# A change to a kernel

A Trainium2 kernel in raw Bass. Each change is traced through the code before it is run; then its result is given, and at the end why.

## The inputs

From the reference program:

~~~python
D_MODEL = 1024
BATCH = 1
SEQ = 512
DEPTH = 1
MEM_LEN = 256
HEAD_DIM = 64
A_HEADS = 8
A_KV_HEADS = 2
A_HALF_WIN = 128
B_HEADS = 8
B_BRANCHES = ((128, 1), (512, 4), (2048, 16))
MIX_WIDTH = (A_HEADS + B_HEADS) * HEAD_DIM
IN_SIZES = (A_HEADS * HEAD_DIM, A_KV_HEADS * HEAD_DIM, A_KV_HEADS * HEAD_DIM,
            B_HEADS * HEAD_DIM, B_HEADS * HEAD_DIM, B_HEADS * HEAD_DIM)
N_BUCKETS = 32
MAX_DISTANCE = 1024
X_HEADS = 4
X_HEAD_DIM = D_MODEL // X_HEADS
N_GROUPS = 4
EXPERTS_PER_GROUP = 8
TOP_K = 2
D_EXPERT = 512
ALPHA = (2.0 * DEPTH) ** 0.25
BETA = (8.0 * DEPTH) ** -0.25
LN_EPS = 1e-5
NEG = -1e30
kernel_name = "hybrid_dilated_window_moe_encoder"
~~~

The reference program's inputs, by name, type and shape:

~~~text
x: float32 [1, 512, 1024]
mem: float32 [1, 256, 1024]
ln_in_g: float32 [1024]
ln_in_b: float32 [1024]
w_in: float32 [1, 1024, 2304]
rel_bias: float32 [32, 16]
sink_a: float32 [1, 8]
norm_a_g: float32 [1, 512]
norm_b_g: float32 [1, 512]
w_out: float32 [1, 1024, 1024]
ln1_g: float32 [1, 1024]
ln1_b: float32 [1, 1024]
xq: float32 [1, 1024, 1024]
xkv: float32 [1, 1024, 2048]
xo: float32 [1, 1024, 1024]
ln2_g: float32 [1, 1024]
ln2_b: float32 [1, 1024]
w_group: float32 [1, 1024, 4]
b_group: float32 [1, 4]
w_router: float32 [1, 1024, 32]
b_router: float32 [1, 32]
w_gate: float32 [1, 4, 8, 1024, 512]
w_up: float32 [1, 4, 8, 1024, 512]
w_down: float32 [1, 4, 8, 512, 1024]
ln3_g: float32 [1, 1024]
ln3_b: float32 [1, 1024]
~~~

## The kernel

This version passes the check below. Parts that the changes do not touch are left out, as marked.

~~~python
from contextlib import ExitStack
import concourse.bass as bass
from concourse import mybir
F32 = mybir.dt.float32
F32R = mybir.dt.float32r
BF16 = mybir.dt.bfloat16
I32 = mybir.dt.int32
U32 = mybir.dt.uint32
ALU = mybir.AluOpType
ACT = mybir.ActivationFunctionType
AX = mybir.AxisListType.X
P = 128
D = 1024
KC = D // P
SEQ = 512
NT = SEQ // P
MEM = 256
MT = MEM // P
HD = 64
XH, XD = 4, 256
NG, EG = 4, 8
NE = NG * EG
FE = 512
FC = FE // P
# ... lines 25 to 28 left out
HALF = 64
UNIT = 4096
LEVELS = SEQ // P
COLS = (LEVELS + 1) * NE
# ... lines 33 to 40 stand in the diff
        ("xo", 1, "DD", None), ("h2T", 4, "AD", None)]
JOBS, EVAC, BANK, _ring = {}, "", [], 0
# ... lines 43 to 48 left out
def job_of(name, i):
    return JOBS[name][i]
def evacs(engine, job):
    return sum(letter in (engine, "B") for letter in EVAC[:job + 1])
SLABS = ["xk0", "xk1", "xv0", "xv1", "qa", "kava", "qb", "kb", "vb", "wo0", "wo1", "xq0", "xq1", "xo0", "xo1"]
LAST = dict(xk0=job_of("xk", 3), xk1=job_of("xk", 7), xv0=job_of("xv", 1), xv1=job_of("xv", 3), qa=job_of("qa", 3),
            kava=job_of("va", 0), qb=job_of("qb", 3), kb=job_of("kb", 3), vb=job_of("vb", 3), wo0=job_of("mix", 3),
# ... lines 56 to 65 left out
        return list(range(NT))
    return [k for k in (tile - 1, tile, tile + 1) if 0 <= k < NT]
# ... lines 68 to 74 stand in the diff
    slab_src = {"xk0": wk(xkv, 0, 512), "xk1": wk(xkv, 512, 1024), "xv0": wk(xkv, 1024, 1536),
                "xv1": wk(xkv, 1536, 2048), "qa": wk(w_in, 0, 512), "kava": wk(w_in, 512, 768),
# ... lines 77 to 82 left out
    with ExitStack() as ctx:
        def sb(name, shape, dt=F32):
            return ctx.enter_context(nc.sbuf_tensor(name, shape, dt))
        def sem(name):
            return ctx.enter_context(nc.semaphore(name))
        PS = ctx.enter_context(nc.psum_tensor("PS", [P, 8, 512], F32))
        arena = -(-nc.sbuf_base // 32) * 32
        units = sb("units", [P, 6 * UNIT])
        R2 = sb("R2", [P, 4096])
        Q = sb("Q", [P, 9216])
# ... lines 93 to 100 left out
        aT_lo = parts("aT_lo", 5 * UNIT, UNIT)[:, :].rearrange("p (k s) -> p k s", k=KC)
# ... lines 102 to 104 left out
        H = sb("H", [P, NT, D])
        aT_hi = parts("aT_hi", 6 * UNIT, 4096)[:, :].rearrange("p (k s) -> p k s", k=KC)
        h2T = R2[:, :].rearrange("p (k s) -> p k s", k=KC)
        Y = R2[:, :].rearrange("p (t f) -> p t f", t=NT)
# ... lines 109 to 114 left out
        va = Q[:, 2560:3072].rearrange("p (t f) -> p t f", t=NT)
# ... lines 116 to 121 left out
        XKV = sb("XKV", [P, 4096])
        xkT = XKV[:, 0:2048].rearrange("p (k s) -> p k s", k=KC)
        xv = XKV[:, 2048:4096].rearrange("p (t f) -> p t f", t=MT)
# ... lines 125 to 127 left out
        XW = sb("XW", [P, 3072])
        toep_a = lambda s: XW[:, s * 3 * P:(s + 1) * 3 * P]
        onehot = XW[0:32, 0:1024]
        maskrow = XW[0:16, 1024:2048]
        biasrow = XW[0:16, 2048:3072]
        xprob = lambda h: (XW[:, 0:1024] if h % 2 == 0 else lnG[:, :]).rearrange("p (t m) -> p t m", t=NT)
        xprobT = XW[:, 1024:3072].rearrange("p (b m s) -> p b m s", b=2, m=MT)
        ident = sb("ident", [P, P])
        relb = sb("relb", [32, 16])
# ... lines 137 to 146 left out
        ssq = sb("ssq", [P, 8])
        rms = sb("rms", [P, 8])
# ... lines 149 to 161 stand in the diff
        posJ = XW[:, 0:NT * COLS].rearrange("p (t c) -> p t c", t=NT)
        rankJ = XW[:, 640:640 + NT * COLS].rearrange("p (t c) -> p t c", t=NT)
# ... lines 164 to 167 left out
        tmp = XW[:, 1584:1712].rearrange("p (t c) -> p t c", t=NT)
        first = XW[:, 1712:1840].rearrange("p (t c) -> p t c", t=NT)
        second = XW[:, 1840:1968].rearrange("p (t c) -> p t c", t=NT)
        small = XW[:, 1968:2016].rearrange("p (n t) -> p n t", t=NT)
        countJ = XW[0:1, 2048:2048 + COLS].bitcast(I32)
# ... lines 173 to 179 left out
        iota_s = sb("iota_s", [P, P], BF16)
        before = sb("before", [P, P], BF16)
# ... lines 182 to 188 stand in the diff
        mem_in = [sem(f"mem_in{t}") for t in range(MT)]
        x_in = [sem(f"x_in{t}") for t in range(NT)]
        lng_in = [sem(f"lng_in{i}") for i in range(4)]
        slab_in = [sem(f"slab_in{i}") for i in range(STAGES)]
# ... lines 193 to 196 left out
        job_done = sem("job_done")
        evac_act = sem("evac_act")
        evac_dve = sem("evac_dve")
# ... lines 200 to 202 left out
        var_ok, rstd_ok, h_ok = map(sem, ["var_ok", "rstd_ok", "h_ok"])
# ... lines 204 to 208 left out
        xpt_act, xpt_dve, xpv_done, xo_act, xo_dve = map(sem, ["xpt_act", "xpt_dve", "xpv_done", "xo_act", "xo_dve"])
        dve_chain, pool_chain, act_chain = map(sem, ["dve_chain", "pool_chain", "act_chain"])
        out_done = sem("out_done")
        router_in = sem("router_in")
# ... lines 213 to 228 stand in the diff
        def waits_evac(eng, job):
            eng.wait_ge(evac_act, evacs("A", job))
# ... lines 231 to 236 stand in the diff
            return ap.rearrange("p (t s) -> p t s", s=P)[:, :, ::-1]
        def tiles(ap):
# ... lines 239 to 253 left out
        def _(sp):
            for t in range(MT):
                sp.dma_start(memR[:, t, :], mem[0, P * t:P * t + P, :]).then_inc(mem_in[t], 16)
            def load_slab(s):
                i = SLABS.index(s)
                if i >= STAGES:
                    sp.wait_ge(job_done, LAST[SLABS[i - STAGES]] + 1)
                if s == "xq0":
                    sp.wait_ge(pv_done, 64)
                if s == "kava":
                    sp.dma_start(slab(s)[:, :, 0:256], slab_src[s]).then_inc(slab_in[i % STAGES], 16)
                elif i == 0:
                    for c in range(PIECES):
                        sp.dma_start(piece(slab(s), s, c), piece(slab_src[s], s, c)).then_inc(first_in[c], 16)
                else:
                    sp.dma_start(slab(s), slab_src[s]).then_inc(slab_in[i % STAGES], 16)
            load_slab("xk0")
            load_slab("xk1")
            for t in range(NT):
                sp.dma_start(H[:, t, :], x[0, P * t:P * t + P, :]).then_inc(x_in[t], 16)
# ... lines 274 to 288 stand in the diff
            sp.wait_ge(job_done, job_of("vb", 3) + 1)
            for q in range(8):
# ... lines 291 to 334 left out
        def _(pool):
            chain = [0]
            def link(ins):
                chain[0] += 1
                ins.then_inc(pool_chain, 1)
                pool.wait_ge(pool_chain, chain[0])
# ... lines 341 to 353 left out
            def layer_rstd(n):
                t = n % NT
                pool.wait_ge(var_ok, n + 1)
                link(nc.gpsimd.tensor_scalar(rstd[:, t:t + 1], meanvar[:, t, 1:2], EPS, None, ALU.add))
                nc.gpsimd.tensor_tensor(rstd[:, t:t + 1], rstd[:, t:t + 1], half_neg[:, 0:1], ALU.pow).then_inc(rstd_ok, 1)
            def split_lo(name):
                i = SLABS.index(name)
                for c in range(PIECES):
                    pool.wait_ge(hi_ok, PIECES * i + c + 1)
                    nc.gpsimd.tensor_tensor(piece(slab_lo(i), name, c), piece(slab(name), name, c),
                                            piece(slab_hi(i), name, c).bitcast(F32), ALU.subtract).then_inc(lo_pool, 1)
# ... lines 365 to 367 left out
            for g in range(2):
                pool.wait_ge(ssq_ok, NT * (g + 1))
# ... lines 370 to 406 stand in the diff
                        pool.wait_ge(yd_ok[s], p * 2 + (u + 1))
                    pool.sem_inc(pool_turn, 1)
                    with pool.If(now > HALF):
                        scatter(u, P)
                    with pool.Else():
                        scatter(u, HALF)
# ... lines 413 to 420 stand in the diff
        @block.scalar
        def _(act):
            act.dma_start(relb[:, :], rel_bias).then_inc(table_in, 16)
            act.dma_start(onehot, bucket_onehot).then_inc(table_in, 16)
# ... lines 425 to 434 left out
            def split_hi(name):
                i = SLABS.index(name)
                if i:
                    act.wait_ge(slab_in[i % STAGES], landings(name))
                if i >= 2:
                    act.wait_ge(job_done, LAST[SLABS[i - 2]] + 1)
                for c in range(PIECES):
                    if i == 0:
                        act.wait_ge(first_in[c], 16)
                    if name in ("wo0", "wo1"):
                        for k in range(2 * c, 2 * c + 2):
                            last = nc.scalar.activation(slab_hi(i)[:, k, :], slab(name)[:, k, :], ACT.Copy,
                                                        scale=gains[:, k:k + 1])
                    else:
                        last = nc.scalar.activation(piece(slab_hi(i), name, c), piece(slab(name), name, c), ACT.Copy)
                    last.then_inc(hi_ok, 1)
            def tile_hi(name, i, dst, backwards=False):
                job = job_of(name, i)
                act.wait_ge(job_done, job + 1)
                nc.scalar.activation(half_tile(dst, i, backwards), PS[:, BANK[job], :].rearrange("p (c s) -> p c s", c=4),
                                     ACT.Copy).then_inc(evac_act, 1)
            for i in range(4):
                tile_hi("memT", i, memT_hi)
            split_hi("xk0")
            for i in my_jobs("xk"):
# ... lines 460 to 470 stand in the diff
                    split_hi("kava")
            split_hi("qb")
            act.wait_ge(job_done, job_of("ka", 0) + 1)
# ... lines 474 to 479 left out
                job_copy(job_of("qb", i), flipped(qbT[:, i, :]), tiles(PS[:, BANK[job_of("qb", i)], :]), -HD ** -0.5)
# ... lines 481 to 537 left out
            def exps(h):
                for u in (2 * h, 2 * h + 1):
# ... lines 540 to 542 left out
                    for i in range(2):
                        nc.scalar.activation(xprob(h)[:, 2 * (u % 2) + i, :], PS[:, u % 4, 256 * i:256 * i + 256], ACT.Exp,
                                             bias=xnmax[:, 2 * u + i:2 * u + i + 1], scale=-1.0,
# ... lines 546 to 564 left out
            load_norm(2, ln2_g, ln2_b)
            act.dma_start(router_w[:, :, 0:NG], w_group[0].rearrange("(k p) n -> p k n", p=P)).then_inc(router_in, 16)
# ... lines 567 to 576 stand in the diff
            act.wait_ge(gexp_in, 2)
# ... lines 578 to 588 stand in the diff
                    def y_left(s):
                        act.wait_ge(down_done[s], p * 2 + (u + 1))
                        nc.scalar.activation(yrow(u)[HALF * s:HALF * s + HALF, 0:512], PS[0:HALF, 5 + s, :],
                                             ACT.Copy).then_inc(ya_ok[s], 1)
                    silu_of(0)
                    with act.If(n > HALF):
# ... lines 595 to 603 stand in the diff
                    with act.If(n > HALF):
                        y_left(1)
                    with act.Else():
                        act.sem_inc(ya_ok[1], 1)
# ... lines 608 to 611 left out
        def _(dve):
            chain = [0]
            def link(ins):
                chain[0] += 1
                ins.then_inc(dve_chain, 1)
                dve.wait_ge(dve_chain, chain[0])
# ... lines 618 to 633 left out
            def norm_apply(n):
                t = n % NT
                dve.wait_ge(var_ok, n + 1)
                dve.wait_ge(lng_in[n // NT], 32)
                link(nc.vector.scalar_tensor_tensor(H[:, t, :], H[:, t, :], meanvar[:, t, 0:1], lnG[:, :],
                                                    ALU.subtract, ALU.mult))
                dve.wait_ge(rstd_ok, n + 1)
                nc.vector.scalar_tensor_tensor(H[:, t, :], H[:, t, :], rstd[:, t:t + 1], lnB[:, :],
                                               ALU.mult, ALU.add).then_inc(h_ok, 1)
            def split_lo(name):
                i = SLABS.index(name)
                for c in range(PIECES):
                    dve.wait_ge(hi_ok, PIECES * i + c + 1)
                    if name in ("wo0", "wo1"):
                        for k in range(2 * c, 2 * c + 2):
                            last = nc.vector.scalar_tensor_tensor(slab_lo(i)[:, k, :], slab(name)[:, k, :], gains[:, k:k + 1],
                                                                  slab_hi(i)[:, k, :].bitcast(F32), ALU.mult, ALU.subtract)
                    else:
                        last = nc.vector.tensor_tensor(piece(slab_lo(i), name, c), piece(slab(name), name, c),
                                                       piece(slab_hi(i), name, c).bitcast(F32), ALU.subtract)
                    last.then_inc(lo_dve, 1)
            def tile_lo(name, i, hi, lo, backwards=False):
                job = job_of(name, i)
                dve.wait_ge(job_done, job + 1)
                dve.wait_ge(evac_act, evacs("A", job))
                nc.vector.tensor_tensor(half_tile(lo, i, backwards), PS[:, BANK[job], :].rearrange("p (c s) -> p c s", c=4),
                                        half_tile(hi, i, backwards).bitcast(F32), ALU.subtract).then_inc(evac_dve, 1)
# ... lines 661 to 672 stand in the diff
                    split_lo("xk1")
                if i == 3:
                    for t in range(NT):
                        norm_stats(t)
                if i == 5:
                    norm_apply(0)
# ... lines 679 to 692 stand in the diff
                    split_lo("kava")
            split_lo("qb")
            job_copy(job_of("va", 0), va.rearrange("p t f -> p (t f)"), PS[:, BANK[job_of("va", 0)], :])
            for i in my_jobs("qb"):
                job_copy(job_of("qb", i), flipped(qbT[:, i, :]), tiles(PS[:, BANK[job_of("qb", i)], :]), -HD ** -0.5)
# ... lines 698 to 707 left out
            for m in range(34):
                if m < 32:
                    for n in (2 * m, 2 * m + 1):
# ... lines 711 to 716 left out
                        if pair < 4:
                            dve.wait_ge(toep_a_in, 16)
                            bias = toep_a(head)[:, x0 - (TZ0 - P):x0 - (TZ0 - P) + w]
# ... lines 720 to 866 left out
            nc.vector.engine_nop().then_inc(chosen_ok, 1)
            tt(small[:, 4, :], small[:, 3, :], small[:, 2, :], ALU.subtract).then_inc(gexp_in, 1)
            link(stt(tmp, second, 2.0, first, ALU.mult, ALU.add))
            link(nc.vector.tensor_copy(rankJ.rearrange("p t (l e) -> p t l e", e=NE),
# ... lines 871 to 885 stand in the diff
            link(reduce(lev[:, 0:1], counts, AX, ALU.max))
            link(ts(lev[:, 1:2], lev[:, 0:1], 1.0 * P, 1.0, ALU.is_gt, ALU.add))
# ... lines 888 to 893 stand in the diff
                ts(idxf[:, 2:3], idx[:, 0:1], 0.0, 1.0 * OOB, ALU.is_equal, ALU.mult)
                ts(idxf[:, 3:4], idx[:, 0:1], 1.0 * SEQ, -1.0 * SEQ, ALU.mult, ALU.add)
                wait_for(ts(idxf[:, 1:2], idx[:, 2:3], 1.0 * P, None, ALU.mult))
# ... lines 897 to 906 stand in the diff
            link(ts(small[:, 7, :], small[:, 4, :], 1.0, None, ALU.add))
            link(nc.vector.reciprocal(small[:, 8, :], small[:, 7, :]))
            link(tt(gatew[:, :, 0], small[:, 8, :], small[:, 6, :], ALU.mult))
# ... lines 910 to 917 stand in the diff
                    seen = [0]
                    def loop_link(ins):
                        seen[0] += 1
                        ins.then_inc(dve_loop, 1)
                        dve.wait_ge(dve_loop, p * (2 * per_visit) + (per_visit * u + seen[0]))
                    n = dve.value_load(countJ[:, col_of(p, u)], min_val=0, max_val=SEQ)
                    if not first_pair(p):
                        dve.wait_ge(row_out[u], p * 16)
                    nc.vector.tensor_copy(sidx[:, u:u + 1], sidx_next[:, u:u + 1]).then_inc(sidx_ok, 1)
                    dve.wait_ge(idxmm_done, p * 2 + (u + 1))
# ... lines 928 to 932 left out
                    def y_right(s):
                        dve.wait_ge(down_done[s], p * 2 + (u + 1))
                        nc.vector.tensor_copy(yrow(u)[HALF * s:HALF * s + HALF, 512:1024],
                                              PS[HALF:P, 5 + s, :]).then_inc(yd_ok[s], 1)
                    gated(0)
                    with dve.If(n > HALF):
# ... lines 939 to 952 stand in the diff
                        y_right(1)
                    with dve.Else():
                        dve.sem_inc(yd_ok[1], 1)
# ... lines 956 to 967 left out
        def _(pe):
            def free(job):
                before = [j for j in range(job) if BANK[j] == BANK[job]]
                if before and EVAC[before[-1]] == "A":
                    pe.wait_ge(evac_act, evacs("A", before[-1]))
                elif before:
                    pe.wait_ge(evac_dve, evacs("D", before[-1]))
            def transposes(job, src, width=4):
                for c in range(width):
                    last = nc.tensor.transpose(PS[:, BANK[job], P * c:P * c + P], src[:, P * c:P * c + P], ident[:, :])
                last.then_inc(job_done, 1)
# ... lines 979 to 997 left out
            pe.wait_ge(ident_ok, 1)
# ... lines 999 to 1010 stand in the diff
            for c in range(PIECES):
                for i in range(4):
                    last = product(PS[:, BANK[job_of("xk", i)], 0:MEM], weight_columns("xk0", i), act_rows(memT_hi, memT_lo),
                                   "xk0", (2 * c, 2 * c + 2))
                    if c == PIECES - 1:
                        last.then_inc(job_done, 1)
            for i in range(4, 8):
                name = f"xk{i // 4}"
# ... lines 1019 to 1033 stand in the diff
                product(PS[:, BANK[job], :], weight_columns(name, c), act_rows(aT_hi, aT_lo),
                        name if c == 0 else None).then_inc(job_done, 1)
# ... lines 1036 to 1051 left out
            def scores(n):
# ... lines 1053 to 1056 left out
                rows = slice(HD * hb, HD * hb + HD)
# ... lines 1058 to 1215 left out
                    nc.tensor.matmul(PS[:, 5, NE * t:NE * t + NE], before[:, :] if s == t else ones[:, :], chosen[:, s, :],
                                     start=(s == 0), stop=(s == t))
# ... lines 1218 to 1243 stand in the diff
                            nc.tensor.matmul(PS[0:HALF, s, :], xgT(u)[:, k, slots], gate_w(u)[:, k, :],
                                             start=(k == 0), stop=(k == KC - 1))
# ... lines 1246 to 1248 left out
                    def down(s):
                        slots = slice(HALF * s, HALF * s + HALF)
                        for k in range(FC):
                            nc.tensor.matmul(PS[0:HALF, 5 + s, :], hidT(u)[:, k, slots], down_w(u)[:, k, 0:512],
                                             start=(k == 0), stop=(k == FC - 1))
                            last = nc.tensor.matmul(PS[HALF:P, 5 + s, :], hidT(u)[:, k, slots], down_w(u)[:, k, 512:1024],
                                                    start=(k == 0), stop=(k == FC - 1))
# ... lines 1256 to 1278 stand in the diff
                        if u or not first_pair(p):
                            pe.wait_ge(ya_ok[s], p * 2 + u)
                            pe.wait_ge(yd_ok[s], p * 2 + u)
# ... lines 1282 to 1289 left out
def shape_tables():
# ... lines 1291 to 1295 left out
    onehot = (np.arange(32)[:, None] == bucket[None]).astype(np.float32)
# ... lines 1297 to 1316 left out
~~~

## The check

Each version is built for the chip and then run in the instruction-level simulator with its race detector on. The run must end, and the outputs must be finite and agree with the reference within bounds. A version can fail by a data race, a semaphore race, a deadlock, NaN or inf, wrong values, a read of memory that it has not written, or a refusal by the build. The simulator fills memory that was never written with NaN and refuses most reads of bytes that still belong to an earlier tile.

## Change 1, to the kernel above

~~~diff
--- before.py
+++ after.py
@@ -33,8 +33,8 @@
 OOB = 4096
 TZW = 896
 TZ0 = 384
-PLAN = [("memT", 4, "BB", None), ("bias", 2, "DD", None), ("xk", 8, "AD", None), ("xv", 4, "AD", None),
-        ("hT", 8, "BB", None), ("qa", 4, "AD", None), ("ka", 1, "A", None), ("va", 1, "D", None), ("qb", 4, "AD", None),
+PLAN = [("memT", 4, "BB", None), ("xk", 8, "AD", None), ("bias", 2, "DD", None), ("xv", 2, "AD", None),
+        ("hT", 4, "BB", None), ("xv", 1, "A", None), ("hT", 4, "BB", None), ("xv", 1, "D", None), ("qa", 4, "AD", None), ("ka", 1, "A", None), ("va", 1, "D", None), ("qb", 4, "AD", None),
         ("kb", 4, "AD", None), ("vb", 4, "AD", None), ("yT", 4, "BB", (4, 5, 4, 5)), ("yT", 4, "BB", (6, 7, 4, 5)),
         ("mix", 7, "DD", None), ("h1T", 4, "BB", (4, 5, 6, 7)), ("mix", 1, "DD", None), ("h1T", 4, "BB", (4, 5, 6, 7)),
         ("xq", 4, "AD", None), ("xq", 4, "AD", (4, 5, 6, 7)), ("xo", 7, "DD", None), ("h2T", 4, "AD", (5, 6, 7, 5)),
@@ -68,7 +68,6 @@
 def build(nc, x, mem, ln_in_g, ln_in_b, w_in, rel_bias, sink_a, norm_a_g, norm_b_g, w_out, ln1_g, ln1_b,
           xq, xkv, xo, ln2_g, ln2_b, w_group, b_group, w_router, b_router, w_gate, w_up, w_down,
           ln3_g, ln3_b, bucket_onehot, band_mask, out):
-    h2_dram = nc.dram_tensor("h2_dram", (SEQ, D), F32, kind="Internal").ap()
     y_dram = nc.dram_tensor("y_dram", (2 * SEQ, D), F32, kind="Internal").ap()
     bias_dram = nc.dram_tensor("bias_dram", (16, 1024), F32, kind="Internal").ap()
     wk = lambda w, a, b: w[0, :, a:b].rearrange("(k p) n -> p k n", p=P)
@@ -149,13 +148,18 @@
         xnmax = sb("xnmax", [P, 16])
         xrsum = sb("xrsum", [P, 16])
         xrinv = sb("xrinv", [P, 16])
-        xg = lambda u: Q[:, 1024 * u:1024 * u + 1024]
-        xgT = lambda u: Q[:, 2048 + 1024 * u:3072 + 1024 * u].rearrange("p (k s) -> p k s", k=KC)
-        hid = Q[:, 4096:4608]
-        silu = Q[:, 4608:5632].rearrange("p (b f) -> p b f", b=2)
-        hidT = lambda u: Q[:, 5632 + 512 * u:6144 + 512 * u].rearrange("p (k s) -> p k s", k=FC)
-        yrow = lambda u: Q[:, 6656 + 1024 * u:7680 + 1024 * u]
-        pick = lambda u: Q[:, 8704 + 256 * u:8960 + 256 * u].bitcast(BF16).rearrange("p (t s) -> p t s", t=NT)
+        h2_part = lambda i: (XKV[:, 2048 * i:2048 * i + 2048] if i < 2 else Q[:, 7168:9216]).bitcast(BF16).rearrange(
+            "p (t f) -> p t f", t=NT)
+        rest = Q[:, 6144:7168]
+        xg = lambda s: R2[:, 2048 + 512 * s:2560 + 512 * s]
+        silu = R2[:, 3072:4096].rearrange("p (b f) -> p b f", b=2)
+        yrow = lambda u: R2[:, 1024 * u:1024 + 1024 * u]
+        xgT = lambda u: Q[:, 1024 * u:1024 + 1024 * u].rearrange("p (k s) -> p k s", k=KC)
+        hid = Q[:, 2048:2560]
+        hidT = lambda u: Q[:, 2560 + 512 * u:3072 + 512 * u].rearrange("p (k s) -> p k s", k=FC)
+        in_bf16 = lambda start: Q[:, start:start + 256].bitcast(BF16).rearrange("p (t s) -> p t s", t=NT)
+        pick = lambda u: in_bf16(3584 + 256 * u)
+        ranked = lambda u: in_bf16(4096 + 256 * u)
         gate_w = lambda u: unit(3 * u).rearrange("p (k n) -> p k n", k=KC)
         up_w = lambda u: unit(3 * u + 1).rearrange("p (k n) -> p k n", k=KC)
         down_w = lambda u: unit(3 * u + 2).rearrange("p (k n) -> p k n", k=FC)
@@ -182,7 +186,6 @@
         ones = sb("ones", [P, P], BF16)
         numbers = sb("numbers", [P, NT, 3], BF16)
         idxf = sb("idxf", [P, 5])
-        gidx = sb("gidx", [P, 2], U32)
         sidx = sb("sidx", [P, 2], U32)
         sidx_next = sb("sidx_next", [P, 2])
         small_in, gain_in, table_in = map(sem, ["small_in", "gain_in", "table_in"])
@@ -213,16 +216,17 @@
         gate_in = [sem(f"gate_in{u}") for u in range(2)]
         up_in = [sem(f"up_in{u}") for u in range(2)]
         down_in = [sem(f"down_in{u}") for u in range(2)]
-        h2_out = sem("h2_out")
+        part_ok, rest_ok = map(sem, ["part_ok", "rest_ok"])
+        parts_act = sem("parts_act")
         logits_done, gexp_in, gexp_ok, chosen_ok, pos_done, table_ok = map(
             sem, ["logits_done", "gexp_in", "gexp_ok", "chosen_ok", "pos_done", "table_ok"])
         pick_ok, idxmm_done, idx_ok, sidx_ok = map(sem, ["pick_ok", "idxmm_done", "idx_ok", "sidx_ok"])
-        row_in = [sem(f"row_in{u}") for u in range(2)]
         row_out = [sem(f"row_out{u}") for u in range(2)]
-        xt2_done, xgt_act, xgt_dve, ht_done, hidt_ok = map(sem, ["xt2_done", "xgt_act", "xgt_dve", "ht_done", "hidt_ok"])
-        gu_done, silu_ok, hid_ok, down_done, ya_ok, yd_ok = (
+        ht_done, hidt_ok = map(sem, ["ht_done", "hidt_ok"])
+        gu_done, silu_ok, hid_ok, down_done, ya_ok, yd_ok, rows_done, rows_ok, xt2_done, xgt_ok = (
             [sem(f"{name}{s}") for s in range(2)]
-            for name in ("gu_done", "silu_ok", "hid_ok", "down_done", "ya_ok", "yd_ok"))
+            for name in ("gu_done", "silu_ok", "hid_ok", "down_done", "ya_ok", "yd_ok", "rows_done", "rows_ok",
+                         "xt2_done", "xgt_ok"))
         dve_loop, alpha_ok, comb_used, pool_turn = map(sem, ["dve_loop", "alpha_ok", "comb_used", "pool_turn"])
         comb_in = [sem(f"comb_in{u}") for u in range(2)]
         block = ctx.enter_context(nc.Block())
@@ -231,6 +235,8 @@
             eng.wait_ge(evac_dve, evacs("D", job))
         def first_pair(p):
             return isinstance(p, int) and p == 0
+        def from_halves(s):
+            return PS[:, 2 + s, :].rearrange("p (c b s) -> p c b s", c=4, b=2)
         def col_of(p, u):
             return slice(2 * p + u, 2 * p + u + 1) if isinstance(p, int) else bass.ds(p * 2 + u, 1)
         def flipped(ap):
@@ -274,15 +280,17 @@
             sp.dma_start(lnG[:, :], ln_in_g.rearrange("(a f) -> a f", a=1).partition_broadcast(P)).then_inc(lng_in[0], 16)
             sp.dma_start(lnB[:, :], ln_in_b.rearrange("(a f) -> a f", a=1).partition_broadcast(P)).then_inc(lng_in[0], 16)
             load_slab("xv0")
+            load_slab("xv1")
+            load_slab("qa")
             sp.wait_ge(evac_dve, evacs("D", job_of("bias", 1)))
             sp.dma_start(bias_dram, biasrow).then_inc(bias_out, 16)
             sp.wait_ge(bias_out, 16)
             sp.dma_start(XW[:, :].rearrange("p (h w) -> p h w", h=8),
                          bass.AP(bias_dram.tensor, 1 + TZ0 - P, [[1, P], [1024, 8], [1, 3 * P]])).then_inc(toep_a_in, 16)
             sp.dma_start(nsink[:, :], sink_a.partition_broadcast(P)).then_inc(small_in, 16)
-            for s in SLABS[3:11]:
+            for s in SLABS[5:11]:
                 load_slab(s)
-                if s == "qa":
+                if s == "kava":
                     for g, gain in enumerate((norm_a_g, norm_b_g)):
                         sp.dma_start(gains[:, 4 * g:4 * g + 4], gain[0].rearrange("(k p) -> p k", p=P),
                                      allow_slow_non_contiguous=True).then_inc(gain_in, 16)
@@ -370,37 +378,33 @@
                 part = slice(NT * g, NT * g + NT)
                 link(nc.gpsimd.tensor_scalar(rms[:, part], ssq[:, part], 1.0 / 512, EPS, ALU.mult, ALU.add))
                 nc.gpsimd.tensor_tensor(rms[:, part], rms[:, part], half_neg[:, part], ALU.pow).then_inc(rms_ok, 1)
-            for n in range(NT, 3 * NT):
-                if n == NT:
-                    split_lo("xq0")
-                if n == 2 * NT:
-                    split_lo("xo1")
+            def h2_parts(t):
+                pool.wait_ge(parts_act, 2 * t + 1)
+                nc.gpsimd.tensor_tensor(rest, H[:, t, :], h2_part(0)[:, t, :], ALU.subtract).then_inc(rest_ok, 1)
+                pool.wait_ge(rest_ok, t + 1)
+                pool.wait_ge(parts_act, 2 * t + 2)
+                nc.gpsimd.tensor_tensor(h2_part(2)[:, t, :], rest, h2_part(1)[:, t, :], ALU.subtract).then_inc(part_ok, 1)
+                pool.wait_ge(part_ok, t + 1)
+            split_lo("xq0")
+            for n in range(NT, 2 * NT):
                 layer_rstd(n)
-            def gather(u, rows):
-                pool.indirect_dma_start(xg(u)[0:rows], None, h2_dram, bass.IndirectOffsetOnAxis(gidx[0:rows, u:u + 1], 0),
-                                        bounds_check=SEQ - 1, oob_is_err=False).then_inc(row_in[u], 16)
+            split_lo("xo1")
+            for n in range(2 * NT, 3 * NT):
+                if n == 3 * NT - 1:
+                    h2_parts(0)
+                layer_rstd(n)
+            for t in range(1, NT):
+                h2_parts(t)
             def scatter(u, rows):
                 pool.indirect_dma_start(y_dram, bass.IndirectOffsetOnAxis(sidx[0:rows, u:u + 1], 0), yrow(u)[0:rows], None,
                                         bounds_check=2 * SEQ - 1, oob_is_err=False).then_inc(row_out[u], 16)
             pool.wait_ge(table_ok, 1)
             pairs = pool.value_load(n_pairs, min_val=NE // 2, max_val=NE // 2 * LEVELS)
-            pool.wait_ge(h2_out, 16 * NT)
-            for w in range(2):
-                pool.wait_ge(idx_ok, w + 1)
-                gather(w, P)
             nc.gpsimd.tensor_scalar(H[:, :, :].rearrange("p t f -> p (t f)"), H[:, :, :].rearrange("p t f -> p (t f)"),
                                     ALPHA, None, ALU.mult).then_inc(alpha_ok, 1)
             def visits(p):
                 for u in range(2):
                     now = pool.value_load(countJ[:, col_of(p, u)], min_val=0, max_val=SEQ)
-                    then = pool.value_load(countJ[:, col_of(p, u + 2)], min_val=0, max_val=SEQ)
-                    pool.wait_ge(idx_ok, p * 2 + (u + 3))
-                    pool.wait_ge(xt2_done, p * 2 + (u + 1))
-                    pool.sem_inc(pool_turn, 1)
-                    with pool.If(then > HALF):
-                        gather(u, P)
-                    with pool.Else():
-                        gather(u, HALF)
                     pool.wait_ge(sidx_ok, p * 2 + (u + 1))
                     for s in range(2):
                         pool.wait_ge(ya_ok[s], p * 2 + (u + 1))
@@ -413,8 +417,6 @@
             visits(0)
             with pool.Fori(1, pairs) as p:
                 visits(p)
-            for u in range(2):
-                pool.wait_ge(row_in[u], pairs * 16 + 16)
             pool.sem_inc(pool_turn, 1)
             for n in range(3 * NT, 4 * NT):
                 layer_rstd(n)
@@ -460,11 +462,13 @@
                 job_copy(job_of("xk", i), xkT[:, i, :], PS[:, BANK[job_of("xk", i)], 0:MEM])
                 if i % 4 == 0:
                     split_hi(("xk1", "xv0")[i // 4])
+            split_hi("xv1")
             for i in my_jobs("xv"):
                 job_copy(job_of("xv", i), xv[:, i % 2, 512 * (i // 2):512 * (i // 2) + 512], PS[:, BANK[job_of("xv", i)], :])
-                split_hi(("xv1", "qa")[i // 2])
-            for i in range(8):
-                tile_hi("hT", i, aT_hi)
+                for j in range(2 * i, 2 * i + 4):
+                    tile_hi("hT", j, aT_hi)
+                if i == 0:
+                    split_hi("qa")
             for i in my_jobs("qa"):
                 job_copy(job_of("qa", i), flipped(qaT[:, i, :]), tiles(PS[:, BANK[job_of("qa", i)], :]), -HD ** -0.5)
                 if i == 0:
@@ -567,10 +571,18 @@
             act.dma_start(router_w[:, :, NG:NR], w_router[0].rearrange("(k p) n -> p k n", p=P)).then_inc(router_in, 16)
             act.dma_start(router_b[:, 0:NG], b_group.partition_broadcast(P)).then_inc(router_in, 16)
             act.dma_start(router_b[:, NG:NR], b_router.partition_broadcast(P)).then_inc(router_in, 16)
+            def h2_parts(t):
+                act.wait_ge(h_ok, 2 * NT + t + 1)
+                nc.scalar.activation(h2_part(0)[:, t, :], H[:, t, :], ACT.Copy).then_inc(parts_act, 1)
+                act.wait_ge(rest_ok, t + 1)
+                nc.scalar.activation(h2_part(1)[:, t, :], rest, ACT.Copy).then_inc(parts_act, 1)
             for i in my_jobs("h2T"):
+                if i == 4:
+                    h2_parts(0)
                 job_copy(job_of("h2T", i), half_tile(h2T, i),
                          PS[:, BANK[job_of("h2T", i)], :].rearrange("p (c s) -> p c s", c=4))
-                act.dma_start(h2_dram[P * (i // 2):P * (i // 2) + P, :], H[:, i // 2, :]).then_inc(h2_out, 16)
+            for t in range(1, NT):
+                h2_parts(t)
             load_norm(3, ln3_g, ln3_b)
             act.wait_ge(gexp_in, 1)
             nc.scalar.activation(gexp, gexp, ACT.Exp).then_inc(gexp_ok, 1)
@@ -578,11 +590,28 @@
             nc.scalar.activation(small[:, 4, :], small[:, 4, :], ACT.Exp).then_inc(gexp_ok, 1)
             act.wait_ge(table_ok, 1)
             pairs = act.value_load(n_pairs, min_val=NE // 2, max_val=NE // 2 * LEVELS)
-            act.wait_ge(xt2_done, 1)
-            nc.scalar.activation(xgT(0)[:, 0:4, :], PS[:, 2, :].rearrange("p (c s) -> p c s", c=4), ACT.Copy).then_inc(xgt_act, 1)
+            def rows_of(s, count):
+                act.wait_ge(rows_done[s], count)
+                nc.scalar.activation(xg(s), PS[:, 2 + s, :], ACT.Copy).then_inc(rows_ok[s], 1)
+            def xgt_of(u, s, count):
+                act.wait_ge(xt2_done[s], count)
+                dst = xgT(u).rearrange("p (b c) s -> p c b s", b=2)[:, :, :, HALF * s:HALF * s + HALF]
+                nc.scalar.activation(dst, from_halves(s), ACT.Copy).then_inc(xgt_ok[s], 1)
+            first_n = act.value_load(countJ[:, 0:1], min_val=0, max_val=SEQ)
+            rows_of(0, 1)
+            with act.If(first_n > HALF):
+                rows_of(1, 1)
+            with act.Else():
+                act.sem_inc(rows_ok[1], 1)
+            xgt_of(0, 0, 1)
+            with act.If(first_n > HALF):
+                xgt_of(0, 1, 1)
+            with act.Else():
+                act.sem_inc(xgt_ok[1], 1)
             def visits(p):
                 for u in range(2):
                     n = act.value_load(countJ[:, col_of(p, u)], min_val=0, max_val=SEQ)
+                    then = act.value_load(countJ[:, col_of(p, u + 1)], min_val=0, max_val=SEQ)
                     def silu_of(s):
                         act.wait_ge(gu_done[s], p * 2 + (u + 1))
                         nc.scalar.activation(silu[HALF:P, s, :], PS[0:HALF, s, :], ACT.Silu).then_inc(silu_ok[s], 1)
@@ -595,9 +624,16 @@
                         silu_of(1)
                     with act.Else():
                         act.sem_inc(silu_ok[1], 1)
-                    act.wait_ge(xt2_done, p * 2 + (u + 2))
-                    nc.scalar.activation(xgT(1 - u)[:, 0:4, :], PS[:, 2, :].rearrange("p (c s) -> p c s", c=4),
-                                         ACT.Copy).then_inc(xgt_act, 1)
+                    rows_of(0, p * 2 + (u + 2))
+                    with act.If(then > HALF):
+                        rows_of(1, p * 2 + (u + 2))
+                    with act.Else():
+                        act.sem_inc(rows_ok[1], 1)
+                    xgt_of(1 - u, 0, p * 2 + (u + 2))
+                    with act.If(then > HALF):
+                        xgt_of(1 - u, 1, p * 2 + (u + 2))
+                    with act.Else():
+                        act.sem_inc(xgt_ok[1], 1)
                     if not first_pair(p):
                         act.wait_ge(row_out[u], p * 16)
                     y_left(0)
@@ -661,12 +697,6 @@
             for i in range(4):
                 tile_lo("memT", i, memT_hi, memT_lo)
             split_lo("xk0")
-            dve.wait_ge(table_in, 48)
-            for i in range(2):
-                job = job_of("bias", i)
-                dve.wait_ge(job_done, job + 1)
-                nc.vector.scalar_tensor_tensor(biasrow[:, 512 * i:512 * i + 512], PS[0:16, BANK[job], :], -1.0,
-                                               maskrow[:, 512 * i:512 * i + 512], ALU.mult, ALU.add).then_inc(evac_dve, 1)
             for i in my_jobs("xk"):
                 job_copy(job_of("xk", i), xkT[:, i, :], PS[:, BANK[job_of("xk", i)], 0:MEM])
                 if i == 1:
@@ -679,14 +709,25 @@
                     split_lo("xv0")
                 if i == 7:
                     norm_apply(1)
+            dve.wait_ge(table_in, 48)
+            for i in range(2):
+                job = job_of("bias", i)
+                dve.wait_ge(job_done, job + 1)
+                nc.vector.scalar_tensor_tensor(biasrow[:, 512 * i:512 * i + 512], PS[0:16, BANK[job], :], -1.0,
+                                               maskrow[:, 512 * i:512 * i + 512], ALU.mult, ALU.add).then_inc(evac_dve, 1)
+            norm_apply(2)
+            norm_apply(3)
             for i in my_jobs("xv"):
+                if i == 3:
+                    for j in range(4, 8):
+                        tile_lo("hT", j, aT_hi, aT_lo)
                 job_copy(job_of("xv", i), xv[:, i % 2, 512 * (i // 2):512 * (i // 2) + 512], PS[:, BANK[job_of("xv", i)], :])
-                norm_apply(2 + i // 2)
-            split_lo("qa")
+                if i == 1:
+                    for j in range(4):
+                        tile_lo("hT", j, aT_hi, aT_lo)
+                    split_lo("qa")
             dve.wait_ge(small_in, 16)
             link(nc.vector.tensor_scalar(nsink[:, :], nsink[:, :], -1.0, None, ALU.mult))
-            for i in range(8):
-                tile_lo("hT", i, aT_hi, aT_lo)
             for i in my_jobs("qa"):
                 job_copy(job_of("qa", i), flipped(qaT[:, i, :]), tiles(PS[:, BANK[job_of("qa", i)], :]), -HD ** -0.5)
                 if i == 1:
@@ -871,15 +912,13 @@
                                        tmp.unsqueeze(2).to_broadcast([P, NT, LEVELS + 1, NE])))
             dve.wait_ge(pos_done, 1)
             link(stt(tmp, PS[:, 5, 0:P].rearrange("p (t c) -> p t c", t=NT), 1.0, chosen, ALU.add, ALU.mult))
-            for level in range(LEVELS + 1):
-                last = ts(posJ[:, :, NE * level:NE * level + NE], tmp, -1.0 - P * level, None, ALU.add)
-            link(last)
+            link(ts(posJ[:, :, 0:NE], tmp, -1.0, None, ALU.add))
             def pick_rows(u, col):
                 for t in range(NT):
-                    last = ts(pick(u)[:, t, :], iota_s[:, :], posJ[:, t, col], rankJ[:, t, col], ALU.is_equal, ALU.mult)
+                    ts(pick(u)[:, t, :], iota_s[:, :], posJ[:, t, col], None, ALU.is_equal)
+                    last = ts(ranked(u)[:, t, :], iota_s[:, :], posJ[:, t, col], rankJ[:, t, col], ALU.is_equal, ALU.mult)
                 last.then_inc(pick_ok, 1)
             pick_rows(0, slice(0, 1))
-            pick_rows(1, slice(1, 2))
             counts = PS[0:1, 5, P:P + NE]
             for level in range(LEVELS + 1):
                 ts(countJ[:, NE * level:NE * level + NE], counts, -1.0 * P * level, 0.0, ALU.add, ALU.max)
@@ -888,6 +927,10 @@
             for level in range(2, LEVELS):
                 link(stt(lev[:, 1:2], lev[:, 0:1], 1.0 * P * level, lev[:, 1:2], ALU.is_gt, ALU.add))
             ts(n_pairs, lev[:, 1:2], NE / 2, None, ALU.mult).then_inc(table_ok, 1)
+            for level in range(1, LEVELS + 1):
+                last = ts(posJ[:, :, NE * level:NE * level + NE], tmp, -1.0 - P * level, None, ALU.add)
+            link(last)
+            pick_rows(1, slice(1, 2))
             def tokens_of_slots(u, wait_for):
                 idx = PS[:, 7, 0:3]
                 ts(idxf[:, 0:1], idx[:, 0:1], -0.5, 1.5, ALU.mult, ALU.add)
@@ -897,10 +940,9 @@
                 wait_for(tt(idxf[:, 1:2], idxf[:, 1:2], idx[:, 1:2], ALU.add))
                 wait_for(stt(idxf[:, 4:5], idxf[:, 1:2], idxf[:, 0:1], idxf[:, 2:3], ALU.mult, ALU.add))
                 wait_for(tt(sidx_next[:, u:u + 1], idxf[:, 4:5], idxf[:, 3:4], ALU.add))
-                nc.vector.tensor_copy(gidx[:, u:u + 1], idxf[:, 4:5]).then_inc(idx_ok, 1)
-            for w in range(2):
-                dve.wait_ge(idxmm_done, w + 1)
-                tokens_of_slots(w, link)
+                nc.vector.engine_nop().then_inc(idx_ok, 1)
+            dve.wait_ge(idxmm_done, 1)
+            tokens_of_slots(0, link)
             dve.wait_ge(gexp_ok, 2)
             link(reduce(small[:, 5, :], gexp, AX, ALU.add))
             link(nc.vector.reciprocal(small[:, 6, :], small[:, 5, :]))
@@ -910,8 +952,6 @@
             link(tt(gatew[:, :, 1], gatew[:, :, 0], small[:, 4, :], ALU.mult))
             dve.wait_ge(table_ok, 1)
             pairs = dve.value_load(n_pairs, min_val=NE // 2, max_val=NE // 2 * LEVELS)
-            dve.wait_ge(xt2_done, 1)
-            nc.vector.tensor_copy(xgT(0)[:, 4:8, :], PS[:, 3, :].rearrange("p (c s) -> p c s", c=4)).then_inc(xgt_dve, 1)
             per_visit = 4
             def visits(p):
                 for u in range(2):
@@ -939,14 +979,10 @@
                         gated(1)
                     with dve.Else():
                         dve.sem_inc(hid_ok[1], 1)
-                    dve.wait_ge(xt2_done, p * 2 + (u + 2))
-                    nc.vector.tensor_copy(xgT(1 - u)[:, 4:8, :],
-                                          PS[:, 3, :].rearrange("p (c s) -> p c s", c=4)).then_inc(xgt_dve, 1)
                     dve.wait_ge(ht_done, p * 2 + (u + 1))
                     nc.vector.tensor_copy(hidT(u), PS[:, 4, :].rearrange("p (c s) -> p c s", c=FC)).then_inc(hidt_ok, 1)
-                    dve.wait_ge(idxmm_done, p * 2 + (u + 3))
-                    dve.wait_ge(row_in[u], p * 16 + 16)
-                    tokens_of_slots(u, loop_link)
+                    dve.wait_ge(idxmm_done, p * 2 + (u + 2))
+                    tokens_of_slots(1 - u, loop_link)
                     assert seen[0] == per_visit
                     y_right(0)
                     with dve.If(n > HALF):
@@ -999,12 +1035,6 @@
             for i in range(4):
                 pe.wait_ge(mem_in[i // 2], 16)
                 transposes(job_of("memT", i), memR[:, i // 2, 512 * (i % 2):512 * (i % 2) + 512])
-            pe.wait_ge(table_in, 48)
-            for i in range(2):
-                job = job_of("bias", i)
-                free(job)
-                nc.tensor.matmul(PS[0:16, BANK[job], :], relb[:, :], onehot[:, 512 * i:512 * i + 512], start=True,
-                                 stop=True).then_inc(job_done, 1)
             waits_evac(pe, job_of("memT", 3))
             for i in range(4):
                 free(job_of("xk", i))
@@ -1019,15 +1049,22 @@
                 free(job_of("xk", i))
                 product(PS[:, BANK[job_of("xk", i)], 0:MEM], weight_columns(name, i % 4), act_rows(memT_hi, memT_lo),
                         name if i % 4 == 0 else None).then_inc(job_done, 1)
+            pe.wait_ge(table_in, 48)
+            for i in range(2):
+                job = job_of("bias", i)
+                free(job)
+                nc.tensor.matmul(PS[0:16, BANK[job], :], relb[:, :], onehot[:, 512 * i:512 * i + 512], start=True,
+                                 stop=True).then_inc(job_done, 1)
             for i in range(4):
                 name = f"xv{i // 2}"
                 free(job_of("xv", i))
                 product(PS[:, BANK[job_of("xv", i)], :], act_columns(memT_hi, memT_lo, i % 2), weight_rows(name),
                         name if i % 2 == 0 else None).then_inc(job_done, 1)
-            for i in range(8):
-                pe.wait_ge(h_ok, i // 2 + 1)
-                free(job_of("hT", i))
-                transposes(job_of("hT", i), H[:, i // 2, 512 * (i % 2):512 * (i % 2) + 512])
+                if i in (1, 2):
+                    for j in range(4 * i - 4, 4 * i):
+                        pe.wait_ge(h_ok, j // 2 + 1)
+                        free(job_of("hT", j))
+                        transposes(job_of("hT", j), H[:, j // 2, 512 * (j % 2):512 * (j % 2) + 512])
             waits_evac(pe, job_of("hT", 7))
             def from_columns(job, name, c):
                 free(job)
@@ -1218,26 +1255,45 @@
             for t in range(NT):
                 last = nc.tensor.matmul(PS[:, 5, P:P + NE], ones[:, :], chosen[:, t, :], start=(t == 0), stop=(t == NT - 1))
             last.then_inc(pos_done, 1)
+            def gather(u, s):
+                slots = slice(HALF * s, HALF * s + HALF)
+                for t in range(NT):
+                    for i in range(3):
+                        first, end = (t == 0 and i == 0), (t == NT - 1 and i == 2)
+                        nc.tensor.matmul(PS[0:HALF, 2 + s, :], pick(u)[:, t, slots], h2_part(i)[:, t, 0:512], start=first, stop=end)
+                        last = nc.tensor.matmul(PS[HALF:P, 2 + s, :], pick(u)[:, t, slots], h2_part(i)[:, t, 512:1024],
+                                                start=first, stop=end)
+                last.then_inc(rows_done[s], 1)
             def slot_tokens(u):
                 for t in range(NT):
-                    last = nc.tensor.matmul(PS[:, 7, 0:3], pick(u)[:, t, :], numbers[:, t, :], start=(t == 0), stop=(t == NT - 1))
+                    last = nc.tensor.matmul(PS[:, 7, 0:3], ranked(u)[:, t, :], numbers[:, t, :], start=(t == 0), stop=(t == NT - 1))
                 last.then_inc(idxmm_done, 1)
-            def turn_rows(u):
-                for c in range(KC):
-                    last = nc.tensor.transpose(PS[:, 2 + c // 4, P * (c % 4):P * (c % 4) + P], xg(u)[:, P * c:P * c + P], ident[:, :])
-                last.then_inc(xt2_done, 1)
+            def turn_rows(s, count):
+                pe.wait_ge(rows_ok[s], count)
+                for c in range(4):
+                    last = nc.tensor.transpose(PS[:, 2 + s, P * c:P * c + P], xg(s)[:, P * c:P * c + P], ident[:, :])
+                last.then_inc(xt2_done[s], 1)
             pe.wait_ge(pick_ok, 1)
+            pe.wait_ge(part_ok, NT)
+            gather(0, 0)
+            pe.wait_ge(table_ok, 1)
+            first_n = pe.value_load(countJ[:, 0:1], min_val=0, max_val=SEQ)
+            with pe.If(first_n > HALF):
+                gather(0, 1)
+            with pe.Else():
+                pe.sem_inc(rows_done[1], 1)
             slot_tokens(0)
-            pe.wait_ge(pick_ok, 2)
-            pe.wait_ge(idx_ok, 1)
-            slot_tokens(1)
-            pe.wait_ge(row_in[0], 16)
-            turn_rows(0)
+            turn_rows(0, 1)
+            with pe.If(first_n > HALF):
+                turn_rows(1, 1)
+            with pe.Else():
+                pe.sem_inc(xt2_done[1], 1)
             pe.wait_ge(table_ok, 1)
             pairs = pe.value_load(n_pairs, min_val=NE // 2, max_val=NE // 2 * LEVELS)
             def visits(p):
                 for u in range(2):
                     n = pe.value_load(countJ[:, col_of(p, u)], min_val=0, max_val=SEQ)
+                    then = pe.value_load(countJ[:, col_of(p, u + 1)], min_val=0, max_val=SEQ)
                     def gate_up(s):
                         slots = slice(HALF * s, HALF * s + HALF)
                         for k in range(KC):
@@ -1256,23 +1312,31 @@
                         last.then_inc(down_done[s], 1)
                     pe.wait_ge(gate_in[u], p * 16 + 16)
                     pe.wait_ge(up_in[u], p * 16 + 16)
-                    pe.wait_ge(xgt_act, p * 2 + (u + 1))
-                    pe.wait_ge(xgt_dve, p * 2 + (u + 1))
+                    for s in range(2):
+                        pe.wait_ge(xgt_ok[s], p * 2 + (u + 1))
                     gate_up(0)
                     with pe.If(n > HALF):
                         gate_up(1)
                     with pe.Else():
                         pe.sem_inc(gu_done[1], 1)
-                    pe.wait_ge(row_in[1 - u], p * 16 + (16 if u == 0 else 32))
-                    turn_rows(1 - u)
-                    pe.wait_ge(pick_ok, p * 2 + (u + 3))
-                    pe.wait_ge(idx_ok, p * 2 + (u + 2))
-                    slot_tokens(u)
+                    pe.wait_ge(pick_ok, p * 2 + (u + 2))
+                    gather(1 - u, 0)
+                    with pe.If(then > HALF):
+                        gather(1 - u, 1)
+                    with pe.Else():
+                        pe.sem_inc(rows_done[1], 1)
+                    pe.wait_ge(idx_ok, p * 2 + (u + 1))
+                    slot_tokens(1 - u)
                     pe.wait_ge(hid_ok[0], p * 2 + (u + 1))
                     pe.wait_ge(hid_ok[1], p * 2 + (u + 1))
                     for c in range(FC):
                         last = nc.tensor.transpose(PS[:, 4, P * c:P * c + P], hid[:, P * c:P * c + P], ident[:, :])
                     last.then_inc(ht_done, 1)
+                    turn_rows(0, p * 2 + (u + 2))
+                    with pe.If(then > HALF):
+                        turn_rows(1, p * 2 + (u + 2))
+                    with pe.Else():
+                        pe.sem_inc(xt2_done[1], 1)
                     pe.wait_ge(down_in[u], p * 16 + 16)
                     pe.wait_ge(hidt_ok, p * 2 + (u + 1))
                     for s in range(2):
~~~

### Trace

**Step 1. The hunks in order.**
- PLAN: bias moves after xk, and xv and hT are interleaved 2/4/1/4/1.
- `h2_dram` is dropped.
- Layout: `h2_part` goes in XKV and Q[7168:9216], `rest` in Q[6144:7168]. `xg`, `silu` and `yrow` move to R2. `xgT`, `hid`, `hidT`, `pick` and the new `ranked` sit in Q[0:4608]. `gidx` is dropped.
- Semaphores: `h2_out`, `row_in`, `xgt_act` and `xgt_dve` go. `part_ok`, `rest_ok`, `parts_act`, `rows_done`, `rows_ok`, `xgt_ok` come, and `xt2_done` becomes a pair.
- SP: xv1 and qa load before the bias wait.
- Pool: `h2_parts` added, gathers removed.
- ACT: new xv/hT order, `h2_parts`, `rows_of`, `xgt_of`.
- DVE: bias after xk, new hT order, `posJ` split, `ranked`, tokens one visit ahead.
- PE: bias moved, hT interleaved, `gather` by matmul into banks 2 and 3, `turn_rows` per half.

**Step 2. Do the three engines follow PLAN?** The order is xk0-7, bias0-1, xv0-1, hT0-3, xv2, hT4-7, xv3. PE's `if i in (1, 2)` with `range(4*i-4, 4*i)` gives hT0-3 after xv1 and hT4-7 after xv2. ACT takes xv0, `range(0, 4)`, xv2, `range(4, 8)`. DVE takes xk, bias, xv1, hT0-3, then hT4-7 before its xv3. The letters A for xv2 and D for xv3 agree with alternate jobs. The counts of `evacs` therefore match. For a "B" bank `free` waits on the DVE count, and `tile_lo` comes after ACT's half.

**Step 3. Can the early part deadlock?** `split_hi("xv1")` waits for xk7, which needs only xk1 parts and a free bank. `split_hi("qa")` waits for xv1's job, already issued before hT0. DVE's `split_lo("qa")` needs that hi, which ACT makes after hT0-3. PE's xv2 needs xv1's lo, whose writer is in left-out lines, as before. SP's earlier qa load waits only on a job that does not need SP's later bias DMA: bias matmuls need `table_in` from ACT. No cycle appears.

**Step 4. Does writing aT before xv2 and xv3 overwrite memT?** `aT_hi` is R2 and `aT_lo` is unit 5. The places of `memT_hi` and `memT_lo` are left out. The printed lines show no overlap, and the question stays open.

**Step 5. h2_parts values and waits.** ACT writes part 0 and raises `parts_act` to 2t+1. Pool forms `rest` and raises `rest_ok` to t+1. ACT writes part 1, count 2t+2, and pool then forms part 2. The next `rest` follows `pool.wait_ge(part_ok, t + 1)` and the wait for ACT's read. Sizes: 2048 fp32 columns are 4096 bf16, that is 4×1024. Three bf16 parts hold nearly all fp32 bits, so the gathered rows keep their values.

**Step 6. Is XKV or Q still in use at h2_parts(0)?** `h_ok` 9 needs tile 0 of xo, which follows all of cross attention, so xkT and xv are dead. The eighth xo job may still run: PLAN has xo 7, h2T 4, xo 1, and pool writes Q[6144:7168] at n = 11, possibly before the last xo job. Where the xo operand lives is left out. It is not R2, since h2T is written there before that job. This remains the chief unseen risk.

**Step 7. Does pool's early h2_parts(0) block layer_rstd(11)?** ACT reaches it after h2T 2, which needs `h_ok` 10 and so rstd 8 and 9, already made. It then needs `h_ok` 9. Nothing there needs rstd 11.

**Step 8. The gather.** For each half, 12 matmuls accumulate into PS[0:64] and 12 into PS[64:128] of bank 2+s. The two groups interleave in one bank but in different quadrants; the Trainium skill's PSUM page says groups in different quadrants are independent. Both operands are bf16. The output is 512 columns, one bank.

**Step 9. The transposed layout.** Row 64b+slot of `xg(s)` holds features 512b to 512b+511. Transposing chunk c gives column 64b+slot, feature 128(4b+c)+p. `from_halves` reads (c, b, s), and the destination is "(b c) s -> c b s", so k = 4b+c. They agree.

**Step 10. Visit counts.** Prelude: `pick_ok` 2, `idxmm_done` 1, `idx_ok` 1, `rows_done` 1. Visit (0,0): PE waits `xgt_ok` 1, `pick_ok` 2, `idx_ok` 1, and raises `idxmm_done` to 2. DVE waits 2, and `tokens_of_slots(1, …)` raises `idx_ok` to 2. Visit (0,1): `pick_ok` 3, `idx_ok` 2, `idxmm_done` 3. Visit (5,0): `pick_ok` 12, `idx_ok` 11, `idxmm_done` 12. The `loop_link` calls are four, equal to `per_visit`. The last visit, pair 63, reads countJ column 128 of 160.

**Step 11. Reuse of banks and buffers.** Banks 2 and 3 are rewritten after both `xgt_ok` waits at the visit's start. ACT overwrites `xg` only after `rows_done`, by which time the old transposes were awaited through `xt2_done`. `pick(u)` and `ranked(u)` are rewritten after `idxmm_done` 2p+u+1, and PE issues gather(u) before that increment; the TensorE page says matmuls complete in program order. `xgT(1-u)` is written after transposes that follow its last gate_up.

**Step 12. Skipped halves.** Can `sem_inc(rows_done[1])` overtake an earlier matmul's increment? An earlier taken half was awaited by ACT, and its `xgt_ok[1]` by PE. The same chain orders `rows_ok[1]` and `xt2_done[1]`; PE awaits `xgt_ok[1]` every visit. ACT and PE branch on the same count (first_n or `then`). `gate_up(1)` reads xgT's upper slots only when n > HALF, the value used to fill them. When it is skipped, hid's upper rows are old bytes; what Q[2048:2560] held is in left-out lines, though `va` at 2560 suggests earlier operands.

**Step 13. R2 aliasing.** h2T is last read by the router logits, before the gather on PE. yrow 0:2048, xg 2048:3072 and silu 3072:4096 are disjoint. `comb` also spans R2, but its y_dram rows need the final scatters. Those follow ACT's last `y_left`, which comes after the final rows_of and xgt_of.

**Step 14. DVE prelude and pool.** posJ level 0 is linked before `pick_rows(0)`; the other levels are linked before `pick_rows(1)`. The `idx_ok` engine_nop follows a linked write. Pool's alpha scaling of H follows its own parts and `table_ok`, hence PE's transposes. `countJ` reads on PE and ACT follow `table_ok`. `pool_turn` has fewer increments, and no printed wait uses it.

**Step 15. Forecast.** No fault closes on the printed lines. The riskiest new access is pool's early write of `rest` in Q beside the last xo job, with memT against aT second; the line that would close it is left out. What is closed is its reuse, by `pool.wait_ge(part_ok, t + 1)`. A pass is forecast, with a data race as the alternative.

Verdict before the run: it passes the check (chance of passing: 73 in 100).

### Result

The version passed the check.

## Why change 1 passed

A near version failed with a data race:

~~~text
PsumBankConflict: PSUM bank conflict (core 0): DVE READ(PS) and the earlier Activation READ(PS) both use PSUM bank 2, partitions 0-31, and nothing orders them: the earlier instruction is Activation instruction #284 and engine DVE is only synchronized with Activation instructions through #282.
Prior Instruction I-1090 : ACT Activation wait:S[xt2_done0]>=1 out=[dt.float32@Q_set:[[9216, 128], [128, 4], [1, 64]]] in=[dt.float32@PS_set+1024:[[4096, 128], [128, 4], [1, 64]], 0, 1, 0] func=ActivationFunctionType.Copy  update:S[xgt_act0]++1
[cut]
~~~

From that version to this one (the hunks that bear on the fault; 4 others are left out):

~~~diff
--- before.py
+++ after.py
@@ -594,7 +594,8 @@
                 act.wait_ge(rows_done[s], count)
                 nc.scalar.activation(xg(s), PS[:, 2 + s, :], ACT.Copy).then_inc(rows_ok[s], 1)
-            def xgt_left(u, s, count):
+            def xgt_of(u, s, count):
                 act.wait_ge(xt2_done[s], count)
-                nc.scalar.activation(xgT(u)[:, 0:4, HALF * s:HALF * s + HALF], from_halves(s)[:, :, 0], ACT.Copy).then_inc(xgt_act[s], 1)
+                dst = xgT(u).rearrange("p (b c) s -> p c b s", b=2)[:, :, :, HALF * s:HALF * s + HALF]
+                nc.scalar.activation(dst, from_halves(s), ACT.Copy).then_inc(xgt_ok[s], 1)
             first_n = act.value_load(countJ[:, 0:1], min_val=0, max_val=SEQ)
             rows_of(0, 1)
@@ -603,9 +604,9 @@
             with act.Else():
                 act.sem_inc(rows_ok[1], 1)
-            xgt_left(0, 0, 1)
+            xgt_of(0, 0, 1)
             with act.If(first_n > HALF):
-                xgt_left(0, 1, 1)
+                xgt_of(0, 1, 1)
             with act.Else():
-                act.sem_inc(xgt_act[1], 1)
+                act.sem_inc(xgt_ok[1], 1)
             def visits(p):
                 for u in range(2):
@@ -629,9 +630,9 @@
                     with act.Else():
                         act.sem_inc(rows_ok[1], 1)
-                    xgt_left(1 - u, 0, p * 2 + (u + 2))
+                    xgt_of(1 - u, 0, p * 2 + (u + 2))
                     with act.If(then > HALF):
-                        xgt_left(1 - u, 1, p * 2 + (u + 2))
+                        xgt_of(1 - u, 1, p * 2 + (u + 2))
                     with act.Else():
-                        act.sem_inc(xgt_act[1], 1)
+                        act.sem_inc(xgt_ok[1], 1)
                     if not first_pair(p):
                         act.wait_ge(row_out[u], p * 16)
@@ -952,13 +953,4 @@
             dve.wait_ge(table_ok, 1)
             pairs = dve.value_load(n_pairs, min_val=NE // 2, max_val=NE // 2 * LEVELS)
-            def xgt_right(u, s, count):
-                dve.wait_ge(xt2_done[s], count)
-                nc.vector.tensor_copy(xgT(u)[:, 4:8, HALF * s:HALF * s + HALF], from_halves(s)[:, :, 1]).then_inc(xgt_dve[s], 1)
-            first_n = dve.value_load(countJ[:, 0:1], min_val=0, max_val=SEQ)
-            xgt_right(0, 0, 1)
-            with dve.If(first_n > HALF):
-                xgt_right(0, 1, 1)
-            with dve.Else():
-                dve.sem_inc(xgt_dve[1], 1)
             per_visit = 4
             def visits(p):
@@ -991,9 +982,4 @@
                     dve.wait_ge(ht_done, p * 2 + (u + 1))
                     nc.vector.tensor_copy(hidT(u), PS[:, 4, :].rearrange("p (c s) -> p c s", c=FC)).then_inc(hidt_ok, 1)
-                    xgt_right(1 - u, 0, p * 2 + (u + 2))
-                    with dve.If(then > HALF):
-                        xgt_right(1 - u, 1, p * 2 + (u + 2))
-                    with dve.Else():
-                        dve.sem_inc(xgt_dve[1], 1)
                     dve.wait_ge(idxmm_done, p * 2 + (u + 2))
                     tokens_of_slots(1 - u, loop_link)
@@ -1328,6 +1314,5 @@
                     pe.wait_ge(up_in[u], p * 16 + 16)
                     for s in range(2):
-                        pe.wait_ge(xgt_act[s], p * 2 + (u + 1))
-                        pe.wait_ge(xgt_dve[s], p * 2 + (u + 1))
+                        pe.wait_ge(xgt_ok[s], p * 2 + (u + 1))
                     gate_up(0)
                     with pe.If(n > HALF):
~~~

The easiest place to break is the copy of the transposed rows out of banks 2 and 3. One transpose bank now holds both feature halves, interleaved by `from_halves`, so splitting the copy between two engines puts both readers in one bank.

The near version did that. ACT ran `xgt_left` on `from_halves(s)[:, :, 0]` and DVE ran `xgt_right` on `from_halves(s)[:, :, 1]`. Both waited only for `xt2_done[s]`. The message shows ACT's copy I-1090, with `wait:S[xt2_done0]>=1`, and a DVE read of bank 2, partitions 0-31, with nothing ordering them. The DVE side is likely `xgt_right(0, 0, 1)`; the message cuts off before naming it. Disjoint columns do not help: the Trainium skill's PSUM page says two reads on the same bank and quadrant collide as well.

Here `nc.scalar.activation(dst, from_halves(s), ACT.Copy).then_inc(xgt_ok[s], 1)` reads both halves in one ACT instruction, and DVE's copy is gone. ACT also reads the gathered rows, in `rows_of`, so only ACT and PE touch these banks in the printed visit code. PE's `pe.wait_ge(xgt_ok[s], p * 2 + (u + 1))` precedes the next `gather`, and `turn_rows` waits for `rows_ok[s]`.

On a chip. No chip run of this version is shown, and a pass in the simulator leaves that open.

The trace in hindsight. Steps 8 to 12 carried the forecast, recounted: 12 matmuls into each pair of quadrants for each half, k = 4b+c, `pick_ok` 12 with `idx_ok` 11 at visit (5,0), and column 128 of 160. Step 11 closed the rewriting of banks 2 and 3, but no step asked whether ACT and DVE could both read one of them, which is the risk the near run shows; the reasons are therefore partial. Steps 4, 6 and 12 rested on left-out lines. The pass settles, for the checker, the memT against aT doubt, the early write of `rest` beside the last xo job, and the old bytes in hid.

To carry over. When a change packs data for two engines into one PSUM bank, check every pair of readers by bank and quadrant, not by column, and find the wait that orders them or see that one engine does all the reading.
